# A change to a kernel

A Trainium2 kernel in Tile for eight cores. Each change is traced through the code before it is run; then its result is given, and at the end why.

## The reference

~~~python
import jax, jax.numpy as jnp
from jax import lax
import numpy as np
D_MODEL = 1024
BATCH = 1
SEQ = 512
DEPTH = 1
GRID_W = 64
CTX_LEN = 256
N_HEADS = 4
D_KEY = D_MODEL // 2
D_VAL = D_MODEL
HEAD_K = D_KEY // N_HEADS
HEAD_V = D_VAL // N_HEADS
DECAY_RANK = 16
DECAY_TAU = 16.0
CHUNK = 64
D_CONV = D_MODEL
CONV_W = 3
D_FF = ((-(-8 * D_MODEL // 3)) + 255) // 256 * 256
EPS = 1e-6
IN_SPLITS = (D_KEY, D_KEY, D_VAL, D_VAL, 2 * DECAY_RANK, D_CONV, D_CONV, D_CONV, D_MODEL, D_MODEL)
N_IN = sum(IN_SPLITS)
kernel_name = "hybrid_gla_shortconv_dit_block"
def rmsnorm(x, g):
    xf = x.astype(jnp.float32)
    y = xf * lax.rsqrt(jnp.mean(xf * xf, axis=-1, keepdims=True) + EPS)
    return (y * g.astype(jnp.float32)).astype(x.dtype)
def modulate(h, shift, scale):
    return h * (1.0 + scale[:, None, :]) + shift[:, None, :]
def gla_chunked(q, k, v, log_a, s0):
    Bn, H, T, K = q.shape
    V = v.shape[-1]
    N = T // CHUNK
    f = lambda t: t.astype(jnp.float32).reshape(Bn, H, N, CHUNK, t.shape[-1])
    q, k, v, log_a = f(q), f(k), f(v), f(log_a)
    q = q * (K ** -0.5)
    b = jnp.cumsum(log_a, axis=3)
    b_mid = b[:, :, :, CHUNK // 2 - 1:CHUNK // 2, :]
    b_last = b[:, :, :, CHUNK - 1:, :]
    causal = jnp.tril(jnp.ones((CHUNK, CHUNK), dtype=bool))
    scores = jnp.einsum('bhnik,bhnjk->bhnij', q * jnp.exp(b - b_mid), k * jnp.exp(b_mid - b))
    scores = jnp.where(causal, scores, 0.0)
    o_intra = jnp.einsum('bhnij,bhnjv->bhniv', scores, v)
    kv = jnp.einsum('bhnjk,bhnjv->nbhkv', k * jnp.exp(b_last - b), v)
    decay = jnp.moveaxis(jnp.exp(b_last[:, :, :, 0, :]), 2, 0)
    def step(s, inp):
        d, kv_n = inp
        return d[..., None] * s + kv_n, s
    s_final, s_before = lax.scan(step, s0.astype(jnp.float32), (decay, kv))
    o_inter = jnp.einsum('bhnik,nbhkv->bhniv', q * jnp.exp(b), s_before)
    return (o_intra + o_inter).reshape(Bn, H, T, V), s_final
def gla_bidir(q, k, v, la_f, la_b, s0_f, s0_b):
    o_f, s_f = gla_chunked(q, k, v, la_f, s0_f)
    flip = lambda t: jnp.flip(t, axis=2)
    o_b, s_b = gla_chunked(flip(q), flip(k), flip(v), flip(la_b), s0_b)
    return o_f + flip(o_b), s_f, s_b
def project(h, w_in, w_dec_up, b_dec):
    Bn, T, _ = h.shape
    z = h @ w_in
    q, k, v, g, dd, cb, cc, ch, ga, gb = jnp.split(z, np.cumsum(IN_SPLITS)[:-1].tolist(), axis=-1)
    dd = dd.reshape(Bn, T, 2, DECAY_RANK)
    zd = jnp.einsum('btdr,drk->dbtk', dd, w_dec_up) + b_dec[:, None, None, :]
    log_a = jax.nn.log_sigmoid(zd.astype(jnp.float32)) / DECAY_TAU
    heads = lambda t, hd: t.reshape(Bn, T, N_HEADS, hd).transpose(0, 2, 1, 3)
    return (heads(q, HEAD_K), heads(k, HEAD_K), heads(v, HEAD_V), g,
            heads(log_a[0], HEAD_K), heads(log_a[1], HEAD_K), cb, cc, ch, ga, gb)
def seq_conv(u, w):
    pad = CONV_W // 2
    T = u.shape[1]
    up = jnp.pad(u, ((0, 0), (pad, pad), (0, 0)))
    y = up[:, 0:T] * w[0]
    for j in range(1, CONV_W):
        y = y + up[:, j:j + T] * w[j]
    return y
def merge_branches(o, g, cb, cc, ch, ga, gb, rows, g_head, w_gla_out, w_conv, w_conv_out, w_mix_out):
    Bn, H, T, V = o.shape
    o = rmsnorm(o, g_head).transpose(0, 2, 1, 3).reshape(Bn, T, H * V).astype(g.dtype)
    y_gla = (o * jax.nn.silu(g)) @ w_gla_out
    u = cc * ch
    if rows is None:
        uc = seq_conv(u, w_conv)
    else:
        uc = seq_conv(u.reshape(Bn * rows, T // rows, -1), w_conv).reshape(Bn, T, -1)
    y_conv = (cb * uc) @ w_conv_out
    merged = jax.nn.sigmoid(ga) * y_gla + jax.nn.sigmoid(gb) * y_conv
    return merged @ w_mix_out
def swiglu(h, w_in, w_out):
    a, b = jnp.split(h @ w_in, 2, axis=-1)
    return (jax.nn.silu(a) * b) @ w_out
def setup_float32(seed: int = 0) -> dict:
    key = jax.random.key(0)
    ks = jax.random.split(key, 20)
    nrm = lambda k, shape, s: jax.random.normal(k, shape, jnp.float32) * s
    return {
        "x": nrm(ks[0], (BATCH, SEQ, D_MODEL), 1.0),
        "c": nrm(ks[1], (BATCH, D_MODEL), 1.0),
        "ctx": nrm(ks[2], (BATCH, CTX_LEN, D_MODEL), 1.0),
        "c_ctx": nrm(ks[3], (D_MODEL,), 1.0),
        "w_ada": nrm(ks[4], (DEPTH, D_MODEL, 6 * D_MODEL), 0.5 * D_MODEL ** -0.5),
        "b_ada": nrm(ks[5], (DEPTH, 6 * D_MODEL), 0.01),
        "g_mix": 1.0 + nrm(ks[6], (DEPTH, D_MODEL), 0.02),
        "w_in": nrm(ks[7], (DEPTH, D_MODEL, N_IN), D_MODEL ** -0.5),
        "w_dec_up": nrm(ks[8], (DEPTH, 2, DECAY_RANK, D_KEY), DECAY_RANK ** -0.5),
        "b_dec": nrm(ks[9], (DEPTH, 2, D_KEY), 0.1),
        "g_head": 1.0 + nrm(ks[10], (DEPTH, HEAD_V), 0.02),
        "w_gla_out": nrm(ks[11], (DEPTH, D_VAL, D_MODEL), D_VAL ** -0.5),
        "w_conv": nrm(ks[12], (DEPTH, CONV_W, D_CONV), CONV_W ** -0.5),
        "w_conv_out": nrm(ks[13], (DEPTH, D_CONV, D_MODEL), D_CONV ** -0.5),
        "w_mix_out": nrm(ks[14], (DEPTH, D_MODEL, D_MODEL), D_MODEL ** -0.5),
        "g_ffn": 1.0 + nrm(ks[15], (DEPTH, D_MODEL), 0.02),
        "w_ffn_in": nrm(ks[16], (DEPTH, D_MODEL, 2 * D_FF), D_MODEL ** -0.5),
        "w_ffn_out": nrm(ks[17], (DEPTH, D_FF, D_MODEL), D_FF ** -0.5),
        "g_final": 1.0 + nrm(ks[18], (D_MODEL,), 0.02),
    }
def reference_float32(x, c, ctx, c_ctx, w_ada, b_ada, g_mix, w_in, w_dec_up, b_dec, g_head, w_gla_out,
              w_conv, w_conv_out, w_mix_out, g_ffn, w_ffn_in, w_ffn_out, g_final):
    rows = x.shape[1] // GRID_W
    bc = ctx.shape[0]
    zeros_state = jnp.zeros((bc, N_HEADS, HEAD_K, HEAD_V), jnp.float32)
    for l in range(DEPTH):
        last = l == DEPTH - 1
        mod_lat = jnp.split(jax.nn.silu(c) @ w_ada[l] + b_ada[l], 6, axis=-1)
        mod_ctx = jnp.split(jax.nn.silu(c_ctx)[None, :] @ w_ada[l] + b_ada[l], 6, axis=-1)
        sh1, sc1, gt1, sh2, sc2, gt2 = mod_lat
        sh1c, sc1c, gt1c, sh2c, sc2c, gt2c = mod_ctx
        pl = project(modulate(rmsnorm(x, g_mix[l]), sh1, sc1), w_in[l], w_dec_up[l], b_dec[l])
        pc = project(modulate(rmsnorm(ctx, g_mix[l]), sh1c, sc1c), w_in[l], w_dec_up[l], b_dec[l])
        o_c, s_cf, s_cb = gla_bidir(pc[0], pc[1], pc[2], pc[4], pc[5], zeros_state, zeros_state)
        o_l, _, _ = gla_bidir(pl[0], pl[1], pl[2], pl[4], pl[5], s_cf, s_cb)
        mix_l = merge_branches(o_l, pl[3], pl[6], pl[7], pl[8], pl[9], pl[10], rows, g_head[l],
                               w_gla_out[l], w_conv[l], w_conv_out[l], w_mix_out[l])
        x = x + gt1[:, None, :] * mix_l
        if not last:
            mix_c = merge_branches(o_c, pc[3], pc[6], pc[7], pc[8], pc[9], pc[10], None, g_head[l],
                                   w_gla_out[l], w_conv[l], w_conv_out[l], w_mix_out[l])
            ctx = ctx + gt1c[:, None, :] * mix_c
        x = x + gt2[:, None, :] * swiglu(modulate(rmsnorm(x, g_ffn[l]), sh2, sc2), w_ffn_in[l], w_ffn_out[l])
        if not last:
            ctx = ctx + gt2c[:, None, :] * swiglu(modulate(rmsnorm(ctx, g_ffn[l]), sh2c, sc2c),
                                                  w_ffn_in[l], w_ffn_out[l])
    return rmsnorm(x, g_final)
_drawn_inputs = setup_float32
def setup_float32(seed=0):
    import zlib
    import numpy as np
    out = dict(_drawn_inputs(seed))
    spreads = {}
    factors = {'ctx': 14.554,
     'c_ctx': 22.611,
     'b_ada': 4.45,
     'g_mix': 6.622,
     'w_dec_up': 3.214,
     'b_dec': 64.0,
     'g_head': 176.717,
     'g_ffn': 64.0,
     'g_final': 23.818}
    for name, (base, spread) in spreads.items():
        noise = np.random.default_rng([zlib.crc32(name.encode()), seed]).standard_normal(out[name].shape)
        drawn = base * np.exp(spread * noise) if base else spread * noise
        out[name] = __import__('jax').numpy.asarray(drawn.astype(out[name].dtype))
    for name, factor in factors.items():
        out[name] = (out[name] * factor).astype(out[name].dtype)
    return out
def setup_inputs():
    return {k: jnp.asarray(v).astype(jnp.bfloat16) for k, v in setup_float32(0).items()}
def reference(**inputs):
    out = reference_float32(**{k: v.astype(jnp.float32) for k, v in inputs.items()})
    return jax.tree.map(lambda v: v.astype(jnp.bfloat16), out)
~~~

## The kernel

This version passes the check below.

~~~python
from contextlib import ExitStack
from concourse import mybir
import concourse.bass as bass
ACT = mybir.ActivationFunctionType
ALU = mybir.AluOpType
ENG = mybir.EngineType
BF = mybir.dt.bfloat16
F32 = mybir.dt.float32
U16 = mybir.dt.uint16
EPS = 1e-6
CORES = ("core_a", "core_b", "hbm")
HEAD = ("core_a", "core_b")
def input_shard_spec():
    return {
        "w_dec_up": (None, None, None, HEAD),
        "b_dec": (None, None, HEAD),
        "g_head": (None, "hbm"),
        "w_conv": (None, None, CORES),
        "w_gla_out": (None, None, CORES),
        "w_conv_out": (None, None, CORES),
        "w_mix_out": (None, None, CORES),
        "w_ffn_out": (None, CORES, None),
        "g_final": (("core_b", "hbm"),),
    }
def kernel(tc, ins, outs):
    nc = tc.nc
    out = outs[0]
    V, A, P, TE, SP = nc.vector, nc.scalar, nc.gpsimd, nc.tensor, nc.sync
    pid = SP.partition_id()
    pid_v = V.partition_id()
    pid_a = A.partition_id()
    with ExitStack() as es:
        sb = es.enter_context(tc.sbuf_pool(name="sb", bufs=1))
        ps = es.enter_context(tc.psum_pool(name="ps", bufs=1))
        TAGS = {"ot": "xs", "w1s": "xn", "pt": "hT", "on0": "wada1", "on1": "xc",
                "fa00": "ek0", "fa01": "eq0", "fa02": "ek1", "fa10": "eq1", "fa11": "wc", "fa12": "ekk1",
                "ccs": "ek0", "t1": "eq0", "u": "ek1", "uc": "eq1", "tga": "ekk1", "tgb": "ekk2", "gs": "sp",
                "chs": "wc", "u0": "wc", "rB0": "Sall0", "rB1": "Sall1"}
        def T(name, shape, dt=BF):
            return sb.tile(shape, dt, name=name, tag=TAGS.get(name, name))
        def PSUM(tag, n):
            def mk(name, shape=(128, 512), dt=F32):
                return ps.tile(list(shape), dt, name=name, tag=tag, bufs=n)
            return mk
        PA, PB, PC = PSUM("A", 4), PSUM("B", 2), PSUM("C", 2)
        mod1g = T("mod1g", [128, 8, 4], F32)
        mod2g = T("mod2g", [128, 8, 4], F32)
        convg = [T(f"convg{i}", [128, 8, 256]) for i in range(2)]
        ogg = [T(f"ogg{i}", [128, 8, 256]) for i in range(2)]
        ssg = [T(f"ssg{i}", [128, 8, 2], F32) for i in range(2)]
        mgg = [T(f"mgg{i}", [128, 8, 256]) for i in range(2)]
        x1g = [T(f"x1g{i}", [128, 8, 256]) for i in range(2)]
        s1g = [T(f"s1g{i}", [128, 8, 2], F32) for i in range(2)]
        fssg = [T(f"fssg{i}", [128, 8, 1], F32) for i in range(2)]
        pg, fing = ogg, mgg
        shared = [mod1g, mod2g, *convg, *ogg, *ssg, *mgg, *x1g, *s1g, *fssg]
        cc = es.enter_context(
            tc.collective(replica_groups=[list(range(8))], shared_outs=[t[:] for t in shared], sems=len(shared) + 4)
        )
        sems = iter(cc.sems)
        es.enter_context(tc.manual_schedule(engines={ENG.PE, ENG.Activation, ENG.DVE, ENG.Pool, ENG.SP}))
        def gather(dst, src, pat="R p f -> S p R f", kind="repeat"):
            sem = next(sems)
            inc = cc.remote_dma_broadcast_einops(dst[:], src, remote_sem=sem, **{kind: pat})
            cc.wait_inc(sem, inc, acquire=[dst[:]])
        def ld(t, ap, eng=SP):
            eng.dma_start(out=t, in_=ap)
        nhalf = T("nhalf", [128, 8], F32)
        P.memset(nhalf[:], -0.5)
        def rpow(o, i, eps, n):
            t = T("rp_" + str(len(rp_n)), [128, 8], F32)
            rp_n.append(0)
            P.tensor_scalar(t[:, 0:n], i, eps, None, ALU.add)
            P.tensor_tensor(o, t[:, 0:n], nhalf[:, 0:n], ALU.pow)
        rp_n = []
        par1 = T("par1", [16, 128])
        par2 = T("par2", [128, 128])
        wada1 = T("wada1", [128, 8, 256])
        xs = T("xs", [128, 4, 1024])
        xc = T("xc", [128, 2, 1024])
        wup32 = T("wup32", [32, 256])
        bd = T("bd", [1, 256])
        ld(par1[0:8, :], ins["c"][0, :].rearrange("(k p) -> k p", p=128), A)
        ld(par1[8:16, :], ins["c_ctx"][:].rearrange("(k p) -> k p", p=128), A)
        PROW = {"gmix": 0, "bada": 8, "gffn": 56, "ghead": 64, "wconv": 65}
        NPAR = 68
        ld(par2[0:8, :], ins["g_mix"][0, :].rearrange("(k p) -> k p", p=128), A)
        ld(par2[8:56, :], ins["b_ada"][0, :].rearrange("(k p) -> k p", p=128), A)
        for tt in range(2):
            ld(xs[:, tt, :], ins["x"][0, tt * 128:(tt + 1) * 128, :])
        ld(wada1[:], ins["w_ada"][0, :, bass.ds(pid * 256, 256)].rearrange("(k p) n -> p k n", p=128))
        ld(par2[56:64, :], ins["g_ffn"][0, :].rearrange("(k p) -> k p", p=128))
        ld(par2[64:65, :], ins["g_head"][:, :])
        ld(par2[65:68, :], ins["w_conv"][0, :, :])
        for tt in range(2, 4):
            ld(xs[:, tt, :], ins["x"][0, tt * 128:(tt + 1) * 128, :])
        ld(xc[:], ins["ctx"][0, :, :].rearrange("(t p) n -> p t n", p=128))
        ident = T("ident", [128, 128])
        ones = T("ones", [128, 128])
        masks = T("masks", [128, 2, 64])
        inc = [T(f"inc{d}", [128, 2, 64]) for d in range(2)]
        Md = [T(f"Md{d}", [128, 2, 64]) for d in range(2)]
        Mu = [T(f"Mu{d}", [128, 128]) for d in range(2)]
        V.memset(ident[:], 0.0)
        V.memset(wup32[:], 0.0)
        V.memset(ones[:], 1.0)
        V.memset(masks[:], 1.0)
        for d in range(2):
            V.memset(inc[d][:], 0.0)
            for hf in range(2):
                V.memset(inc[d][64 * hf:64 * hf + 64, hf, :], 1.0)
            V.memset(Mu[d][:], 1.0)
        P.affine_select(out=ident[:], in_=ident[:], pattern=[[-1, 128]], compare_op=ALU.not_equal,
                        fill=1.0, base=0, channel_multiplier=1)
        for d in range(2):
            pt_, cm_ = (1, -1) if d == 0 else (-1, 1)
            for hf in range(2):
                sl = slice(64 * hf, 64 * hf + 64)
                P.affine_select(out=inc[d][sl, hf, :], in_=inc[d][sl, hf, :], pattern=[[pt_, 64]],
                                compare_op=ALU.is_ge, fill=0.0, base=0, channel_multiplier=cm_)
                P.affine_select(out=masks[sl, d, :], in_=masks[sl, d, :], pattern=[[pt_, 64]],
                                compare_op=ALU.is_ge, fill=0.0, base=0, channel_multiplier=cm_)
            P.affine_select(out=Mu[d][:], in_=Mu[d][:], pattern=[[-pt_, 128]], compare_op=ALU.is_gt, fill=0.0,
                            base=0, channel_multiplier=-cm_)
        rep = T("rep", [32, 4, 32])
        V.tensor_copy(rep[:], ident[0:32, 0:32].unsqueeze(1).to_broadcast([32, 4, 32]))
        for d in range(2):
            V.tensor_copy(Md[d][:], inc[d][:])
            for hf in range(2):
                sub = slice(64 * hf + 32 * d, 64 * hf + 32 * d + 32)
                V.tensor_scalar(Md[d][sub, hf, :], Md[d][sub, hf, :], -1.0, None, ALU.add)
                V.memset(Md[d][sub, hf, 31 + d:32 + d], 1.0)
        for d in range(2):
            ld(wup32[16 * d:16 * d + 16, 128 * d:128 * d + 128], ins["w_dec_up"][0, d, :, :])
        ld(bd[:], ins["b_dec"][:, :, :].rearrange("o d k -> o (d k)"))
        w_in = ins["w_in"]
        w_q = T("w_q", [128, 8, 128])
        w_dd = T("w_dd", [128, 8, 32])
        ld(w_dd[:], w_in[0, :, 3072:3104].rearrange("(k p) n -> p k n", p=128))
        def win(t, start, n=128):
            ld(t, w_in[0, :, bass.ds(start, n)].rearrange("(k p) n -> p k n", p=128))
            return t
        hd = (pid // 2) * 128
        w_kv = T("w_kv", [128, 8, 256])
        cp = PC("cp", [128, 16], BF)
        TE.transpose(cp[:], par1[:], ident[0:16, 0:16])
        cth = T("cth", [128, 16], F32)
        cs = T("cs", [128, 2, 8])
        A.activation(cth[:], cp[:], ACT.Tanh, scale=0.5)
        V.scalar_tensor_tensor(cs[:].rearrange("p a b -> p (a b)"), cth[:], 1.0, cp[:], ALU.add, ALU.mult)
        warm = T("warm", [128, 1], F32)
        junk = T("junk", [128, 256])
        ssx = T("ssx", [128, 6], F32)
        rx = T("rx", [128, 6], F32)
        xn = T("xn", [128, 6, 1024])
        xtp = [PA(f"xtp{j}", [128, 2, 512], BF) for j in range(4)]
        xcp = []
        def srct(i):
            return xs[:, i, :] if i < 4 else xc[:, i - 4, :]
        def stat(i):
            A.activation(xn[:, i, :], srct(i), ACT.Square, accum_out=ssx[:, i:i + 1])
            rpow(rx[:, i:i + 1], ssx[:, i:i + 1], 1024.0 * EPS, 1)
        def norm(i):
            V.tensor_scalar(xn[:, i, :], srct(i), rx[:, i:i + 1], 32.0, ALU.mult, ALU.mult)
        def trans(i):
            for k in range(8):
                dst = xtp[k // 2][:, k % 2, i * 128:(i + 1) * 128] if i < 4 else xcp[k // 4][:, k % 4, (i - 4) * 128:(i - 3) * 128]
                TE.transpose(dst, xn[:, i, k * 128:(k + 1) * 128], ident[:])
        def heat(n):
            hp = PC("heat")
            for _ in range(n):
                TE.matmul(hp[:], lhsT=ident[:], rhs=xs[:, 0, 0:512], start=True, stop=True)
        wup = T("wup", [128, 256])
        pcol = T("pcol", [128, NPAR], F32)
        def col(name, i=0, n=1):
            return pcol[:, PROW[name] + i:PROW[name] + i + n]
        stat(0)
        stat(1)
        stat(2)
        norm(0)
        norm(1)
        heat(4)
        trans(0)
        m1p = PC("m1p", [128, 2, 2])
        for t in range(2):
            for k in range(8):
                TE.matmul(m1p[:, t, :], lhsT=wada1[:, k, t * 128:(t + 1) * 128], rhs=cs[:, :, k], start=(k == 0), stop=(k == 7))
        m1s = T("m1s", [128, 4], F32)
        V.tensor_scalar(m1s[:], m1p[:].rearrange("p a b -> p (a b)"), 0.5, None, ALU.mult)
        gather(mod1g, m1s[:])
        P.memset(w_kv[0:1, 0, 0:1], 0.0)
        stat(3)
        trans(1)
        pp = PC("pp", [128, 128], BF)
        TE.transpose(pp[:, 0:NPAR], par2[0:NPAR, :], ident[0:NPAR, 0:NPAR])
        heat(1)
        norm(2)
        trans(2)
        V.tensor_copy(pcol[:], pp[:, 0:NPAR])
        b1p = T("b1p", [128, 8], F32)
        V.tensor_scalar(b1p[:], col("bada", 8, 8), 1.0, None, ALU.add)
        norm(3)
        trans(3)
        wupp = PC("wupp", [128, 256])
        TE.matmul(wupp[:], lhsT=rep[:].rearrange("p a b -> p (a b)"), rhs=wup32[:], start=True, stop=True)
        m1v = mod1g[:].rearrange("p r (t c) -> p (r t) c", c=2)
        Am = T("Am", [128, 8, 2], F32)
        Bm = T("Bm", [128, 8, 2], F32)
        V.tensor_tensor(Am[:], m1v[:, 8:16, :], b1p[:].unsqueeze(2).to_broadcast([128, 8, 2]), ALU.add)
        V.tensor_tensor(Am[:], Am[:], col("gmix", 0, 8).unsqueeze(2).to_broadcast([128, 8, 2]), ALU.mult)
        V.tensor_tensor(Bm[:], m1v[:, 0:8, :], col("bada", 0, 8).unsqueeze(2).to_broadcast([128, 8, 2]), ALU.add)
        heat(2)
        win(w_kv[:, :, 0:128], hd + 512)
        win(w_q[:], hd)
        win(w_kv[:, :, 128:256], pid * 128 + 1024)
        ws = {}
        for name, c0 in (("g", 2048), ("cc", 4128), ("ch", 5152), ("cb", 3104), ("ga", 6176), ("gb", 7200)):
            ws[name] = T("w_" + name, [128, 8, 128])
            win(ws[name][:], pid * 128 + c0)
            if name == "cb":
                wada2 = T("wada2", [128, 8, 512])
                ld(wada2[:], ins["w_ada"][0, :, bass.ds(pid * 512 + 2048, 512)].rearrange("(k p) n -> p k n", p=128))
        xown = T("xown", [128, 4, 128])
        ld(xown[:], ins["x"][0, :, bass.ds(pid * 128, 128)].rearrange("(t p) n -> p t n", p=128))
        wo = {}
        for name in ("w_conv_out", "w_gla_out", "w_mix_out"):
            wo[name] = T("s_" + name, [128, 8, 128])
            ld(wo[name][:], ins[name][0, :, :].rearrange("(k p) n -> p k n", p=128))
        w1 = T("w1", [128, 8, 2, 352])
        for half in range(2):
            ld(w1[:, :, half, :], ins["w_ffn_in"][0, :, bass.ds(pid * 352 + 2816 * half, 352)].rearrange("(k p) n -> p k n", p=128))
        xcp.extend(PB(f"xcp{j}", [128, 4, 256], BF) for j in range(2))
        stat(5)
        stat(4)
        hT = T("hT", [128, 8, 512])
        hc = T("hc", [128, 8, 256])
        def hT_evac(k, eng):
            pin = xtp[k // 2][:, k % 2, :]
            if eng is V:
                V.tensor_scalar(hT[:, k, :], pin, Am[:, k, 0:1], Bm[:, k, 0:1], ALU.mult, ALU.add)
            else:
                A.activation(hT[:, k, :], pin, ACT.Identity, scale=Am[:, k, 0:1], bias=Bm[:, k, 0:1])
        for k in (0, 1, 4):
            hT_evac(k, V)
        for k in (6, 7, 5):
            hT_evac(k, A)
        norm(5)
        for k in (2, 3):
            hT_evac(k, V)
        norm(4)
        V.tensor_copy(wup[:], wupp[:])
        A.activation(warm[:], ones[:, 0:1], ACT.Softplus)
        def proj(pt, w, rhs, ks=range(8)):
            for k in ks:
                TE.matmul(pt[:], lhsT=w[:, k, :], rhs=rhs[:, k, :], start=(k == 0), stop=(k == 7))
        dds = T("dds", [128, 768])
        def dd_proj(p, h):
            for i, k in enumerate((0, 1, 5, 2, 6, 3, 4, 7)):
                j = i % 4
                TE.matmul(p[32 * j:32 * j + 32, :], lhsT=w_dd[:, k, :], rhs=h[:, k, :], start=(i < 4), stop=(i >= 4))
        sp = T("sp", [128, 6, 2, 128])
        bdr = bd[:].unsqueeze(1).to_broadcast([1, 2, 256])
        def zp_mm(j, mk):
            zp = mk(f"zp{j}", [128, 2, 256])
            TE.matmul(zp[:], lhsT=ones[0:1, :], rhs=bdr, start=True, stop=False)
            for t in range(2):
                tok = (2 * j + t) * 128
                TE.matmul(zp[:, t, :], lhsT=dds[:, tok:tok + 128], rhs=wup[:], start=False, stop=(t == 1))
            A.activation(sp[:, 2 * j:2 * j + 2, :, :].rearrange("p t d k -> p (t d k)"), zp[:].rearrange("p t n -> p (t n)"),
                         ACT.Softplus, scale=-1.0)
        I16 = 1.0 / 16.0
        ddp = PC("ddp")
        kp = PA("kp")
        vp = PA("vp", [128, 4, 128])
        kvc = PA("kvc", [128, 512])
        qp = PA("qp")
        DD = (0, 1, 6, 4, 7, 2, 5, 3)
        kps = iter(DD)
        def kp_mm():
            k = next(kps)
            TE.matmul(kp[:], lhsT=w_kv[:, k, 0:128], rhs=hT[:, k, :], start=(k == 0), stop=(k == 3))
        for _ in range(3):
            kp_mm()
        trans(5)
        for _ in range(4):
            kp_mm()
        trans(4)
        for i, k in enumerate(DD):
            j = i % 4
            TE.matmul(ddp[32 * j:32 * j + 32, :], lhsT=w_dd[:, k, :], rhs=hT[:, k, :], start=(i < 4), stop=(i >= 4))
        kp_mm()
        proj(qp, w_q, hT, range(0, 1))
        def hc_evac(k, eng):
            pin = xcp[k // 4][:, k % 4, :]
            if eng is V:
                V.tensor_scalar(hc[:, k, :], pin, Am[:, k, 1:2], Bm[:, k, 1:2], ALU.mult, ALU.add)
            else:
                A.activation(hc[:, k, :], pin, ACT.Identity, scale=Am[:, k, 1:2], bias=Bm[:, k, 1:2])
        for k in (0, 1):
            hc_evac(k, A)
        A.copy(dds[:, 256:768], ddp[:])
        for k in (4, 5, 6, 7, 2, 3):
            hc_evac(k, V)
        zp_mm(1, PC)
        ddc = vp[:, 0:2, :].rearrange("p t n -> p (t n)")
        for i, k in enumerate((4, 5, 6, 7, 0, 1, 2, 3)):
            j = i % 4
            TE.matmul(ddc[32 * j:32 * j + 32, :], lhsT=w_dd[:, k, :], rhs=hc[:, k, :], start=(i < 4), stop=(i >= 4))
        zp_mm(2, PC)
        V.tensor_copy(dds[:, 0:256], ddc)
        kcp = kvc[:, 0:256]
        def kc_mm(ks):
            for k in ks:
                TE.matmul(kcp, lhsT=w_kv[:, k, 0:128], rhs=hc[:, k, :], start=(k == 0), stop=(k == 7))
        zp_mm(0, PC)
        A.activation(warm[:], ones[:, 0:1], ACT.Exp)
        dfp = []
        for d in range(2):
            p = PB(f"df{d}", [128, 4, 128])
            for t in range(4):
                TE.matmul(p[:, t, :], lhsT=sp[:, 2 + t, d, :], rhs=Md[d][:].rearrange("p a b -> p (a b)"), start=True, stop=True)
            dfp.append(p)
        ek = [T(f"ek{d}", [128, 512], F32) for d in range(2)]
        eq = [T(f"eq{d}", [128, 512], F32) for d in range(2)]
        emid = [T(f"emid{d}", [128, 8], F32) for d in range(2)]
        edec = [T(f"edec{d}", [128, 8], F32) for d in range(2)]
        ke = [T(f"ke{d}", [128, 8, 64]) for d in range(2)]
        kk = [T(f"kk{d}", [128, 8, 64]) for d in range(2)]
        qe = [T(f"qe{d}", [128, 8, 64]) for d in range(2)]
        qi = [T(f"qi{d}", [128, 8, 64]) for d in range(2)]
        wc = T("wc", [128, 2, 256], F32)
        kkc = T("kkc", [128, 2, 256])
        vs = T("vs", [128, 6, 128])
        sT = T("sT", [128, 2, 4, 128])
        P.memset(sT[:], 0.0)
        kkT = T("kkT", [128, 2, 6, 128])
        def flat(t):
            return t[:].rearrange("p n c -> p (n c)")
        def v_proj(p, h, n):
            for t in range(n):
                for k in range(8):
                    TE.matmul(p[:, t, :], lhsT=h[:, k, t * 128:(t + 1) * 128], rhs=w_kv[:, k, 128:256], start=(k == 0), stop=(k == 7))
        kc_mm(range(8))
        ctp = PC("ctp", [128, 2, 2, 128])
        for d in range(2):
            for t in range(2):
                more = t == d
                TE.matmul(ctp[:, d, t, :], lhsT=sp[:, t, d, :], rhs=Mu[d][:], start=True, stop=not more)
                if more:
                    TE.matmul(ctp[:, d, t, :], lhsT=sp[:, 1 - t, d, :], rhs=ones[:], start=False, stop=True)
        vcp = kvc[:, 256:512].rearrange("p (t n) -> p t n", t=2)
        v_proj(vcp, hc, 2)
        v_proj(vp, hT, 4)
        lo, hi = slice(0, 32), slice(32, 64)
        for d in range(2):
            eqv = eq[d][:].rearrange("p (n c) -> p n c", c=64)
            ekv = ek[d][:].rearrange("p (n c) -> p n c", c=64)
            mc, oc = (31, 63) if d == 0 else (32, 0)
            A.activation(eq[d][:], flat(dfp[d]), ACT.Exp, scale=-I16)
            A.activation(ek[d][:], flat(dfp[d]), ACT.Exp, scale=I16)
            V.memset(ekv[:, :, mc:mc + 1], 1.0)
            V.tensor_tensor(flat(ke[d]), kp[:], ek[d][:], ALU.mult)
            P.tensor_tensor(kk[d][:], ke[d][:], eqv[:, :, oc:oc + 1].to_broadcast([128, 8, 64]), ALU.mult)
        A.activation(wc[:].rearrange("p a b -> p (a b)"), ctp[:].rearrange("p d t n -> p (d t n)"), ACT.Exp, scale=-I16)
        V.tensor_tensor(kkc[:], kcp.unsqueeze(1).to_broadcast([128, 2, 256]), wc[:], ALU.mult)
        for d in range(2):
            eqv = eq[d][:].rearrange("p (n c) -> p n c", c=64)
            mc, oc = (31, 63) if d == 0 else (32, 0)
            V.tensor_copy(emid[d][:], eqv[:, :, mc])
            V.tensor_tensor(edec[d][:], eqv[:, :, mc], eqv[:, :, oc], ALU.mult)
        A.copy(vs[:, 0:2, :], vcp)
        A.copy(vs[:, 2:6, :], vp[:])
        def kk_T(d):
            kt = PB(f"kTp{d}", [128, 4, 128], BF)
            for t in range(4):
                TE.transpose(kt[:, t, :], kk[d][:, 2 * t:2 * t + 2, :].rearrange("p n c -> p (n c)"), ident[:])
            return kt
        kt0 = kk_T(0)
        A.copy(kkT[:, 0, 2:6, :], kt0[:])
        proj(qp, w_q, hT, range(1, 2))
        kTc = PC("kTc", [128, 2, 2, 128], BF)
        for d in range(2):
            for t in range(2):
                TE.transpose(kTc[:, d, t, :], kkc[:, d, t * 128:(t + 1) * 128], ident[:])
        V.tensor_copy(kkT[:, :, 0:2, :], kTc[:])
        proj(qp, w_q, hT, range(2, 4))
        kt1 = kk_T(1)
        Sall = [T(f"Sall{d}", [128, 8, 128], F32) for d in range(2)]
        Sb = [T(f"Sb{d}", [128, 8, 128]) for d in range(2)]
        s0p = PC("s0p", [128, 2, 128])
        for d in range(2):
            for t in range(2):
                TE.matmul(s0p[:, d, :], lhsT=kkT[:, d, t, :], rhs=vs[:, t, :], start=(t == 0), stop=(t == 1))
        proj(qp, w_q, hT, range(4, 8))
        for d in range(2):
            mc = 31 + d
            V.memset(eq[d][:].rearrange("p (n c) -> p n c", c=64)[:, :, mc:mc + 1], 1.0)
            V.scalar_tensor_tensor(flat(qe[d]), qp[:], 128.0 ** -0.5, eq[d][:], ALU.mult, ALU.mult)
        for d in range(2):
            P.tensor_tensor(qi[d][:], qe[d][:], emid[d][:].unsqueeze(2).to_broadcast([128, 8, 64]), ALU.mult)
        A.copy(kkT[:, 1, 2:6, :], kt1[:])
        for d in range(2):
            A.copy(Sall[d][:, 0, :], s0p[:, d, :])
        kvt = {}
        kv00 = PA("kv00", [128, 4, 128])
        gp = PA("gp")
        kv01 = PA("kv01", [128, 4, 128])
        kvps = [[kv00, kv01], [PB(f"kv1{hf}", [128, 4, 128]) for hf in range(2)]]
        def kv_mm(d, prs):
            for pr in prs:
                for hf in range(2):
                    n = 2 * pr + hf
                    sl = slice(64 * hf, 64 * hf + 64)
                    TE.matmul(kvps[d][hf][:, pr, :], lhsT=kkT[sl, d, 2 + pr, :], rhs=vs[sl, 2 + pr, :], start=True, stop=True)
                    kvt[(d, n if d == 0 else 7 - n)] = kvps[d][hf][:, pr, :]
        kv_mm(0, range(4))
        kv_mm(1, (3, 2, 1, 0))
        proj(gp, ws["g"], hT, range(0, 4))
        A.activation(warm[:], ones[:, 0:1], ACT.Silu)
        def state(d, steps):
            for step in steps:
                n = step if d == 0 else 7 - step
                V.scalar_tensor_tensor(Sall[d][:, step + 1, :], Sall[d][:, step, :], edec[d][:, n:n + 1], kvt[(d, step)], ALU.mult, ALU.add)
        scp = [PC(f"scp{d}", [128, 4, 2, 64]) for d in range(2)]
        for d in range(2):
            qa = hi if d == 0 else lo
            for pr in range(4):
                TE.matmul(scp[d][:, pr, :, qa], lhsT=ke[d][:, 2 * pr:2 * pr + 2, :].rearrange("p a b -> p (a b)"), rhs=qe[d][:, 2 * pr:2 * pr + 2, qa],
                          start=True, stop=True)
        for d in range(2):
            qb, o0 = (lo, 0) if d == 0 else (hi, 32)
            for n in range(8):
                b = 64 * (n % 2)
                TE.matmul(scp[d][b + o0:b + o0 + 32, n // 2, n % 2, qb], lhsT=ke[d][:, n, qb], rhs=qe[d][:, n, qb], start=True, stop=True)
        proj(gp, ws["g"], hT, range(4, 8))
        sg = T("sg", [128, 512], F32)
        ccs = T("ccs", [128, 512], F32)
        def select(d):
            qa, qb = (hi, lo) if d == 0 else (lo, hi)
            o0 = 32 * d
            for hf in range(2):
                b = 64 * hf
                for rows, q in ((slice(b, b + 64), qa), (slice(b + o0, b + o0 + 32), qb)):
                    nr = rows.stop - rows.start
                    V.copy_predicated(sT[rows, d, :, b + q.start:b + q.stop], masks[rows, d, q].unsqueeze(1).to_broadcast([nr, 4, 32]).bitcast(U16),
                                      scp[d][rows, :, hf, q])
        for hf in range(2):
            b = 64 * hf
            for rows, q in ((slice(b, b + 64), hi), (slice(b, b + 32), lo)):
                A.copy(sT[rows, 0, :, b + q.start:b + q.stop], scp[0][rows, :, hf, q])
            for rows, q in ((slice(b + 32, b + 64), hi), (slice(b, b + 32), lo)):
                tri = sT[rows, 0, :, b + q.start:b + q.stop]
                P.affine_select(out=tri, in_=tri, pattern=[[0, 4], [1, 32]], compare_op=ALU.is_ge, fill=0.0,
                                base=0, channel_multiplier=-1)
        def states(steps):
            for step in steps:
                for d in range(2):
                    state(d, (step,))
        states(range(4))
        for d in range(2):
            A.copy(Sb[d][:, 0:4, :], Sall[d][:, 0:4, :])
        A.activation(sg[:], gp[:], ACT.Silu)
        states(range(4, 7))
        for d in range(2):
            A.copy(Sb[d][:, 4:8, :], Sall[d][:, 4:8, :])
        ccp = PA("ccp")
        proj(ccp, ws["cc"], hT)
        m2p = PB("m2p", [128, 4])
        for t in range(4):
            for k in range(8):
                TE.matmul(m2p[:, t:t + 1], lhsT=wada2[:, k, t * 128:(t + 1) * 128], rhs=cs[:, 0, k:k + 1], start=(k == 0), stop=(k == 7))
        select(1)
        m2s = T("m2s", [128, 4], F32)
        V.tensor_scalar(m2s[:], m2p[:], 0.5, None, ALU.mult)
        gh16 = T("gh16", [128, 1], F32)
        V.tensor_scalar(gh16[:], col("ghead"), 16.0, None, ALU.mult)
        og = [T(f"og{i}", [128, 256]) for i in range(2)]
        osq = [T(f"osq{i}", [128, 256]) for i in range(2)]
        for h2 in range(2):
            op = PC(f"op{h2}", [128, 4, 64])
            for n in range(4 * h2, 4 * h2 + 4):
                i = n - 4 * h2
                for d in range(2):
                    TE.matmul(op[:, i, :], lhsT=Sb[d][:, n if d == 0 else 7 - n, :], rhs=qi[d][:, n, :], start=(i == 0 and d == 0), stop=False)
            for j in range(2):
                pr = 2 * h2 + j
                for d in range(2):
                    TE.matmul(op[:, 2 * j:2 * j + 2, :], lhsT=vs[:, 2 + pr, :], rhs=sT[:, d, pr, :], start=False, stop=(j == 1 and d == 1))
            opf = flat(op)
            V.scalar_tensor_tensor(og[h2][:], opf, gh16[:], sg[:, h2 * 256:(h2 + 1) * 256], ALU.mult, ALU.mult)
            gather(ogg[h2], og[h2][:])
            A.activation(osq[h2][:], opf, ACT.Square)
        A.copy(ccs[:], ccp[:])
        chp = PA("chp")
        proj(chp, ws["ch"], hT, range(3))
        for h2 in range(2):
            ssp = PB(f"ssp{h2}", [128, 2])
            for t in range(2):
                TE.matmul(ssp[:, t:t + 1], lhsT=osq[h2][:, t * 128:(t + 1) * 128], rhs=ones[:, 0:1], start=True, stop=True)
            ssr = T(f"ssr{h2}", [128, 2], F32)
            V.tensor_scalar(ssr[:], ssp[:], 128.0 * EPS, None, ALU.add)
            gather(ssg[h2], ssr[:])
        gather(mod2g, m2s[:])
        proj(chp, ws["ch"], hT, range(3, 8))
        identf = T("identf", [128, 128], F32)
        V.tensor_scalar(identf[:], ident[:], 32.0, None, ALU.mult)
        rhs_ = {}
        def rpre(i):
            hs = T(f"hs{i}", [128, 4, 2], F32)
            rh = T(f"rh{i}", [128, 4, 2])
            sv = ssg[i][:].rearrange("p (h v) t -> p h v t", v=2)
            V.tensor_tensor(hs[:], sv[:, :, 0, :], sv[:, :, 1, :], ALU.add)
            P.tensor_tensor(rh[:].rearrange("p a b -> p (a b)"), hs[:].rearrange("p a b -> p (a b)"), nhalf[:], ALU.pow)
            rhs_[i] = rh
        u = T("u", [128, 8, 64], F32)
        uc = T("uc", [128, 8, 64], F32)
        V.tensor_tensor(flat(u), chp[:], ccs[:], ALU.mult)
        V.tensor_scalar(flat(uc), flat(u), col("wconv", 1), None, ALU.mult)
        V.scalar_tensor_tensor(uc[:, :, 1:64], u[:, :, 0:63], col("wconv", 0), uc[:, :, 1:64], ALU.mult, ALU.add)
        rpre(0)
        rpre(1)
        V.scalar_tensor_tensor(uc[:, :, 0:63], u[:, :, 1:64], col("wconv", 2), uc[:, :, 0:63], ALU.mult, ALU.add)
        cbp = PA("cbp")
        proj(cbp, ws["cb"], hT)
        cm = [T(f"cm{i}", [128, 256]) for i in range(2)]
        tg = {}
        for name in ("ga", "gb"):
            tg[name] = T("t" + name, [128, 512], F32)
        def gate(name, i):
            p = PA(f"{name}p{i}", [128, 256])
            sl = slice(256 * i, 256 * i + 256)
            for k in range(8):
                TE.matmul(p[:], lhsT=ws[name][:, k, :], rhs=hT[:, k, sl], start=(k == 0), stop=(k == 7))
            A.activation(tg[name][:, sl], p[:], ACT.Tanh, scale=0.5)
        t1 = T("t1", [128, 512], F32)
        mgb = [T(f"mgb{i}", [128, 256]) for i in range(2)]
        rpbs = {}
        def rspread(i):
            rB = T(f"rB{i}", [128, 4, 256])
            for hh in range(2):
                rp = PB(f"rp{i}{hh}", [128, 2, 2, 128])
                for j in range(2):
                    for t in range(2):
                        TE.matmul(rp[:, j, t, :], lhsT=rhs_[i][:, 2 * hh + j, t:t + 1].to_broadcast([128, 128]), rhs=ident[:], start=True, stop=True)
                A.copy(rB[:, 2 * hh:2 * hh + 2, :], rp[:].rearrange("p j t n -> p j (t n)"))
            return rB
        def onorm(i, rB, eng, hs):
            for h in hs:
                eng.tensor_tensor(on[i][:, 2 * h:2 * h + 2, :], ogg[i][:, 2 * h:2 * h + 2, :],
                                  rB[:, h, :].unsqueeze(1).to_broadcast([128, 2, 256]), ALU.mult)
        on = [T(f"on{i}", [128, 8, 256]) for i in range(2)]
        def y_conv(i):
            sl = slice(256 * i, 256 * i + 256)
            ycp = PA(f"ycp{i}", [128, 256])
            for k in range(8):
                TE.matmul(ycp[:], lhsT=wo["w_conv_out"][:, k, :], rhs=convg[i][:, k, :], start=(k == 0), stop=(k == 7))
            V.scalar_tensor_tensor(t1[:, sl], tg["gb"][:, sl], 1.0, ycp[:], ALU.add, ALU.mult)
        def y_gla(i, on):
            sl = slice(256 * i, 256 * i + 256)
            ygp = PA(f"ygp{i}", [128, 256])
            proj(ygp, wo["w_gla_out"], on)
            mg = T(f"mg{i}", [128, 256], F32)
            V.scalar_tensor_tensor(mg[:], tg["ga"][:, sl], 1.0, ygp[:], ALU.add, ALU.mult)
            return mg
        def merge(i, mg):
            sl = slice(256 * i, 256 * i + 256)
            V.tensor_tensor(mgb[i][:], mg[:], t1[:, sl], ALU.add)
            gather(mgg[i], mgb[i][:])
        MT = [(0, 128), (128, 256), (256, 352)]
        w1s = T("w1s", [128, 8, 2, 352])
        gs = T("gs", [128, 2, 512])
        def scale_w1(ks):
            for k in ks:
                if k < 5:
                    V.tensor_scalar(w1s[:, k, :, :], w1[:, k, :, :], A2[:, k:k + 1], None, ALU.mult)
                else:
                    A.mul(w1s[:, k, :, :], w1[:, k, :, :], A2[:, k:k + 1])
        def scale_w2(ms):
            for m in ms:
                n = MT[m][1] - MT[m][0]
                V.tensor_tensor(w2[0:n, m, :], w2[0:n, m, :], gs[0:n, :, :].rearrange("p a b -> p (a b)"), ALU.mult)
        gate("ga", 0)
        for i in range(2):
            V.tensor_tensor(cm[i][:], cbp[:, 256 * i:256 * i + 256], flat(uc)[:, 256 * i:256 * i + 256], ALU.mult)
            gather(convg[i], cm[i][:])
        m2 = T("m2", [128, 32], F32)
        V.tensor_tensor(m2[:], mod2g[:].rearrange("p r t -> p (r t)"), col("bada", 16, 32), ALU.add)
        gt1 = T("gt1", [128, 1], F32)
        A.mul(gt1[:], m2[:, bass.ds(pid_a, 1)], 0.5)
        sh2b = T("sh2b", [128, 8])
        V.tensor_copy(sh2b[:], m2[:, 8:16])
        gt2b = T("gt2b", [128, 8])
        V.tensor_copy(gt2b[:], m2[:, 24:32])
        A2 = T("A2", [128, 8], F32)
        V.scalar_tensor_tensor(A2[:], m2[:, 16:24], 1.0, col("gffn", 0, 8), ALU.add, ALU.mult)
        w2 = T("w2", [128, 3, 1024])
        V.memset(w2[0:1, 0, 0:1], 0.0)
        ld(w2[:, 0:2, :], ins["w_ffn_out"][0, 0:256, :].rearrange("(k p) n -> p k n", p=128))
        ld(w2[0:96, 2, :], ins["w_ffn_out"][0, 256:352, :])
        gfin = T("gfin", [128, 256])
        ld(gfin[:], ins["g_final"][:].partition_broadcast(128))
        gate("ga", 1)
        rB0 = rspread(0)
        onorm(0, rB0, V, range(4))
        gate("gb", 0)
        rB1 = rspread(1)
        onorm(1, rB1, V, (0, 1))
        onorm(1, rB1, P, (2, 3))
        mg0 = y_gla(0, on[0])
        y_conv(0)
        merge(0, mg0)
        xop = PC("xop", [128, 4, 128], BF)
        for t in range(4):
            TE.transpose(xop[:, t, :], xown[:, t, :], ident[:])
        gate("gb", 1)
        xoT = T("xoT", [128, 512])
        A.copy(xoT[:], flat(xop))
        scale_w1((5, 0))
        y_conv(1)
        scale_w1((1, 2, 6, 7))
        x1s, xqs = [], []
        for i in range(2):
            x1s.append(T(f"x1_{i}", [128, 256]))
            xqs.append(T(f"xq{i}", [128, 256]))
        def mix(i):
            mxp = PA(f"mxp{i}", [128, 256])
            proj(mxp, wo["w_mix_out"], mgg[i])
            V.scalar_tensor_tensor(x1s[i][:], mxp[:], gt1[:], xoT[:, 256 * i:256 * i + 256], ALU.mult, ALU.add)
            A.activation(xqs[i][:], x1s[i][:], ACT.Square)
        def mix_ss(i):
            s1p = PC(f"s1p{i}", [128, 2])
            for t in range(2):
                TE.matmul(s1p[:, t:t + 1], lhsT=xqs[i][:, t * 128:(t + 1) * 128], rhs=ones[:, 0:1], start=True, stop=True)
            s1r = T(f"s1r{i}", [128, 2], F32)
            V.tensor_scalar(s1r[:], s1p[:], 128.0 * EPS, None, ALU.add)
            gather(s1g[i], s1r[:])
        for hh in range(2):
            gr = PB(f"gr{hh}", [128, 4, 128])
            for j in range(4):
                TE.matmul(gr[:, j, :], lhsT=gt2b[:, 4 * hh + j:4 * hh + j + 1].to_broadcast([128, 128]), rhs=ident[:], start=True, stop=True)
            A.copy(gs[:, hh, :], flat(gr))
        bfp = PC("bfp", [128, 2, 3])
        def bfp_mm(half):
            for m, (a, b) in enumerate(MT):
                for k in range(8):
                    TE.matmul(bfp[0:b - a, half, m:m + 1], lhsT=w1[:, k, half, a:b], rhs=sh2b[:, k:k + 1], start=(k == 0), stop=(k == 7))
        bfp_mm(0)
        mix(0)
        gather(x1g[0], x1s[0][:])
        mg1 = y_gla(1, on[1])
        merge(1, mg1)
        mix_ss(0)
        scale_w1((3, 4))
        bfp_mm(1)
        heat(3)
        bf = T("bf", [128, 2, 3], F32)
        A.copy(bf[:, :, 0:2], bfp[:, :, 0:2])
        A.copy(bf[0:96, :, 2:3], bfp[0:96, :, 2:3])
        scale_w2((0, 1))
        f = T("f", [128, 3, 512])
        r1s, x1o = {}, {}
        rrs = {}
        def ffn_norm_a(i):
            s1 = T(f"s1_{i}", [128, 2], F32)
            V.tensor_reduce(s1[:], s1g[i][:].rearrange("p r t -> p t r"), axis=mybir.AxisListType.X, op=ALU.add)
            rrs[i] = T(f"rr{i}", [128, 2], F32)
            P.tensor_tensor(rrs[i][:], s1[:], nhalf[:, 0:2], ALU.pow)
        def ffn_norm_b(i):
            r1p = PC(f"r1p{i}", [128, 2, 128])
            for t in range(2):
                TE.matmul(r1p[:, t, :], lhsT=rrs[i][:, t:t + 1].to_broadcast([128, 128]), rhs=identf[:], start=True, stop=True)
            r1s[i] = T(f"r1_{i}", [128, 256], F32)
            A.copy(r1s[i][:], flat(r1p))
        def ffn_own(i):
            x1o[i] = T(f"x1o{i}", [128, 2, 128])
            V.tensor_copy(x1o[i][:], x1g[i][:, bass.ds((pid_v % 4) * 2, 2), bass.ds((pid_v // 4) * 128, 128)])
        def ffn1_mm(i, m):
            a, b = MT[m]
            fp = PA(f"fp{i}{m}", [128, 2, 256])
            for half in range(2):
                for k in range(8):
                    TE.matmul(fp[0:b - a, half, :], lhsT=w1s[:, k, half, a:b], rhs=x1g[i][:, k, :], start=(k == 0), stop=(k == 7))
            return fp
        def ffn1_act(i, m, fp):
            sl = slice(256 * i, 256 * i + 256)
            a, b = MT[m]
            n = b - a
            fa = T(f"fa{i}{m}", [128, 2, 256], F32)
            V.tensor_tensor(fa[0:n], fp[0:n], r1s[i][0:n, :].unsqueeze(1).to_broadcast([n, 2, 256]), ALU.mult)
            fs = T(f"fs{i}{m}", [128, 256])
            A.activation(fs[0:n], fa[0:n, 0, :], ACT.Silu, bias=bf[0:n, 0, m:m + 1])
            V.scalar_tensor_tensor(f[0:n, m, sl], fa[0:n, 1, :], bf[0:n, 1, m:m + 1], fs[0:n], ALU.add, ALU.mult)
        def ffn1_split(i, m):
            sl = slice(256 * i, 256 * i + 256)
            a, b = MT[m]
            n = b - a
            fa = T(f"fa{i}{m}", [128, 2, 256], F32)
            fs = T(f"fs{i}{m}", [128, 256])
            for half in range(2):
                fp = PA(f"fp{i}{m}{half}", [128, 256])
                for k in range(8):
                    TE.matmul(fp[0:n, :], lhsT=w1s[:, k, half, a:b], rhs=x1g[i][:, k, :], start=(k == 0), stop=(k == 7))
                V.tensor_tensor(fa[0:n, half, :], fp[0:n, :], r1s[i][0:n, :], ALU.mult)
                if half == 0:
                    A.activation(fs[0:n], fa[0:n, 0, :], ACT.Silu, bias=bf[0:n, 0, m:m + 1])
            V.scalar_tensor_tensor(f[0:n, m, sl], fa[0:n, 1, :], bf[0:n, 1, m:m + 1], fs[0:n], ALU.add, ALU.mult)
        def ffn1(i, m):
            ffn1_act(i, m, ffn1_mm(i, m))
        pt = T("pt", [128, 2, 8, 256])
        blk = [(t, ch) for t in range(2) for ch in range(2)]
        def ffn2_alloc(i):
            return [(PA if t == 0 else PC)(f"pp{i}{t}{ch}") for t, ch in blk]
        def ffn2_mm(i, pps, m):
            n = MT[m][1] - MT[m][0]
            for (t, ch), pp2 in zip(blk, pps):
                tok = 256 * i + 128 * t
                TE.matmul(pp2[:], lhsT=f[0:n, m, tok:tok + 128], rhs=w2[0:n, m, ch * 512:(ch + 1) * 512], start=(m == 0), stop=(m == 2))
        def ffn2_out(i, pps):
            for (t, ch), pp2 in zip(blk, pps):
                dst = pt[:, i, 4 * t + 2 * ch:4 * t + 2 * ch + 2, :].rearrange("p a b -> p (a b)")
                if ch == 0:
                    A.copy(dst, pp2[:])
                else:
                    V.tensor_copy(dst, pp2[:])
            gather(pg[i], pt[:, i, :, :], pat="R p S f -> S p R f", kind="rearrange")
        def total_mm(i):
            xf = PB(f"xf{i}", [128, 256])
            for j in range(2):
                TE.matmul(xf[:, j * 128:(j + 1) * 128], lhsT=x1o[i][:, j, :], rhs=ident[:], start=(j == 0), stop=False)
            for s in range(8):
                TE.matmul(xf[:], lhsT=ident[:], rhs=pg[i][:, s, :], start=False, stop=(s == 7))
            return xf
        def total(i, xf):
            xg = T(f"xg{i}", [128, 256])
            fss = T(f"fss{i}", [128, 1], F32)
            A.activation(junk[:], xf[:], ACT.Square, accum_out=fss[:])
            V.scalar_tensor_tensor(xg[:], xf[:], 32.0, gfin[:], ALU.mult, ALU.mult)
            gather(fssg[i], fss[:])
            gather(fing[i], xg[:])
        ot = T("ot", [128, 4, 1024])
        rfs = {}
        def final_a(i):
            fs2 = T(f"fs2{i}", [128, 2], F32)
            V.tensor_reduce(fs2[:], fssg[i][:].rearrange("p (t c) o -> p t (c o)", c=4), axis=mybir.AxisListType.X, op=ALU.add)
            rfs[i] = T(f"rf{i}", [128, 2], F32)
            rpow(rfs[i][:], fs2[:], 1024.0 * EPS, 2)
        def final_b(i):
            rf = rfs[i]
            for t in range(2):
                tt = 2 * i + t
                src_ = fing[i][:, 4 * t:4 * t + 4, :].rearrange("p a b -> p (a b)")
                if t == 0:
                    V.tensor_scalar(ot[:, tt, :], src_, rf[:, t:t + 1], None, ALU.mult)
                else:
                    A.mul(ot[:, tt, 640:1024], src_[:, 640:1024], rf[:, t:t + 1])
                    V.tensor_scalar(ot[:, tt, 0:640], src_[:, 0:640], rf[:, t:t + 1], None, ALU.mult)
                ld(out[0, tt * 128:(tt + 1) * 128, :], ot[:, tt, :], SP if t == 0 else A)
        ffn_norm_a(0)
        fp00 = ffn1_mm(0, 0)
        mix(1)
        gather(x1g[1], x1s[1][:])
        scale_w2((2,))
        ffn_norm_b(0)
        ffn_own(0)
        ffn1_act(0, 0, fp00)
        fp01 = ffn1_mm(0, 1)
        mix_ss(1)
        ffn1_act(0, 1, fp01)
        ffn_norm_a(1)
        ffn1(0, 2)
        ffn_own(1)
        fp10 = ffn1_mm(1, 0)
        ffn_norm_b(1)
        ffn1_act(1, 0, fp10)
        pps0 = ffn2_alloc(0)
        for m in range(3):
            ffn2_mm(0, pps0, m)
        ffn2_out(0, pps0)
        ffn1(1, 1)
        pps1 = ffn2_alloc(1)
        ffn2_mm(1, pps1, 0)
        ffn1_split(1, 2)
        ffn2_mm(1, pps1, 1)
        ffn2_mm(1, pps1, 2)
        ffn2_out(1, pps1)
        xf0 = total_mm(0)
        total(0, xf0)
        heat(4)
        xf1 = total_mm(1)
        final_a(0)
        total(1, xf1)
        final_b(0)
        final_a(1)
        final_b(1)
~~~

## The check

Each version is built for the chip and then run in the instruction-level simulator with its race detector on. The run must end, and the outputs must be finite and agree with the reference within bounds. A version can fail by a data race, a semaphore race, a deadlock, NaN or inf, wrong values, a read of memory that it has not written, or a refusal by the build. The simulator fills memory that was never written with NaN and refuses most reads of bytes that still belong to an earlier tile. Tile gives a tile its slot at its first write; tiles of one tag take their slots in the order in which the code first writes them, while other ready work may be reordered; a deadlock over slots is found when the kernel is built. The race detector takes semaphore waits and drains, with what follows from them, as order. Queue order serves between TensorE's matmuls and transposes, except in the row-tile case below; on another engine it does not order a compute instruction's write after an earlier compute instruction's read, whatever the distance. It also counts as data races, when nothing orders them, two engines on one PSUM bank and 32-partition quadrant, reads included; two matmuls from different row tiles of one tiling mode into one bank and quadrant; and two Pool instructions in which different Q7 cores both read or both write the same 16 partitions, the cores being counted from each operand's start partition. A wait on an engine's compute instruction covers its earlier compute instructions. Most reads of SBUF or PSUM bytes last written under another tensor's name are refused, padding included.

## Change 1, to the kernel above

~~~diff
--- before.py
+++ after.py
@@ -94,7 +94,6 @@
         ld(par2[65:68, :], ins["w_conv"][0, :, :])
         for tt in range(2, 4):
             ld(xs[:, tt, :], ins["x"][0, tt * 128:(tt + 1) * 128, :])
-        ld(xc[:], ins["ctx"][0, :, :].rearrange("(t p) n -> p t n", p=128))
         ident = T("ident", [128, 128])
         ones = T("ones", [128, 128])
         masks = T("masks", [128, 2, 64])
@@ -130,13 +129,9 @@
                 sub = slice(64 * hf + 32 * d, 64 * hf + 32 * d + 32)
                 V.tensor_scalar(Md[d][sub, hf, :], Md[d][sub, hf, :], -1.0, None, ALU.add)
                 V.memset(Md[d][sub, hf, 31 + d:32 + d], 1.0)
-        for d in range(2):
-            ld(wup32[16 * d:16 * d + 16, 128 * d:128 * d + 128], ins["w_dec_up"][0, d, :, :])
-        ld(bd[:], ins["b_dec"][:, :, :].rearrange("o d k -> o (d k)"))
         w_in = ins["w_in"]
         w_q = T("w_q", [128, 8, 128])
         w_dd = T("w_dd", [128, 8, 32])
-        ld(w_dd[:], w_in[0, :, 3072:3104].rearrange("(k p) n -> p k n", p=128))
         def win(t, start, n=128):
             ld(t, w_in[0, :, bass.ds(start, n)].rearrange("(k p) n -> p k n", p=128))
             return t
@@ -160,6 +155,14 @@
         def stat(i):
             A.activation(xn[:, i, :], srct(i), ACT.Square, accum_out=ssx[:, i:i + 1])
             rpow(rx[:, i:i + 1], ssx[:, i:i + 1], 1024.0 * EPS, 1)
+        ssh = T("ssh", [128, 6], F32)
+        def stat_half(i):
+            A.activation(xn[:, i, 0:512], xs[:, i, 0:512], ACT.Square, accum_out=ssx[:, i:i + 1])
+            V.scalar_tensor_tensor(xn[:, i, 512:1024], xs[:, i, 512:1024], 1.0, xs[:, i, 512:1024], ALU.mult, ALU.mult, accum_out=ssh[:, i:i + 1])
+        def stat_end(i):
+            t = T(f"sth{i}", [128, 1], F32)
+            P.tensor_scalar(t[:], ssx[:, i:i + 1], ssh[:, i:i + 1], 1024.0 * EPS, ALU.add, ALU.add)
+            P.tensor_tensor(rx[:, i:i + 1], t[:], nhalf[:, 0:1], ALU.pow)
         def norm(i):
             V.tensor_scalar(xn[:, i, :], srct(i), rx[:, i:i + 1], 32.0, ALU.mult, ALU.mult)
         def trans(i):
@@ -176,11 +179,8 @@
             return pcol[:, PROW[name] + i:PROW[name] + i + n]
         stat(0)
         stat(1)
-        stat(2)
         norm(0)
-        norm(1)
         heat(4)
-        trans(0)
         m1p = PC("m1p", [128, 2, 2])
         for t in range(2):
             for k in range(8):
@@ -188,8 +188,16 @@
         m1s = T("m1s", [128, 4], F32)
         V.tensor_scalar(m1s[:], m1p[:].rearrange("p a b -> p (a b)"), 0.5, None, ALU.mult)
         gather(mod1g, m1s[:])
-        P.memset(w_kv[0:1, 0, 0:1], 0.0)
-        stat(3)
+        P.memset(xc[0:1, 0, 0:1], 0.0)
+        P.memset(xc[0:1, 1, 0:1], 0.0)
+        for tt in (1, 0):
+            ld(xc[:, tt, :], ins["ctx"][0, tt * 128:(tt + 1) * 128, :])
+        norm(1)
+        trans(0)
+        stat_half(2)
+        stat_end(2)
+        stat_half(3)
+        stat_end(3)
         trans(1)
         pp = PC("pp", [128, 128], BF)
         TE.transpose(pp[:, 0:NPAR], par2[0:NPAR, :], ident[0:NPAR, 0:NPAR])
@@ -211,7 +219,11 @@
         V.tensor_tensor(Bm[:], m1v[:, 0:8, :], col("bada", 0, 8).unsqueeze(2).to_broadcast([128, 8, 2]), ALU.add)
         heat(2)
         win(w_kv[:, :, 0:128], hd + 512)
+        ld(w_dd[:], w_in[0, :, 3072:3104].rearrange("(k p) n -> p k n", p=128))
         win(w_q[:], hd)
+        for d in range(2):
+            ld(wup32[16 * d:16 * d + 16, 128 * d:128 * d + 128], ins["w_dec_up"][0, d, :, :])
+        ld(bd[:], ins["b_dec"][:, :, :].rearrange("o d k -> o (d k)"))
         win(w_kv[:, :, 128:256], pid * 128 + 1024)
         ws = {}
         for name, c0 in (("g", 2048), ("cc", 4128), ("ch", 5152), ("cb", 3104), ("ga", 6176), ("gb", 7200)):
~~~

### Trace

1. Hunks in order.
 - Hunk 1 drops the single `xc` load.
 - Hunk 2 drops the early loads of `wup32` (two [16,128] blocks), `bd` and `w_dd`.
 - Hunk 3 adds `ssh` [128,6] F32, `stat_half` and `stat_end` (with `sth2`, `sth3`, [128,1] F32).
 - Hunk 4 drops `stat(2)` and moves `norm(1)` and `trans(0)` down.
 - Hunk 5 drops the `w_kv` memset and `stat(3)`. It adds two one-element memsets on `xc`, two `xc` loads gated by them, `norm(1)`, `trans(0)`, and the half stats for 2 and 3.
 - Hunk 6 re-adds the `w_dd`, `wup32` and `bd` loads among the weight loads after `heat(2)`.

2. Hunk 1 and the first part of hunk 5: `xc`. First write is now `P.memset(xc[0:1, 0, 0:1], 0.0)`, then `ld(xc[:, tt, :], ...)` for tt = 1, 0. Each load covers [128,1024], so together they fill both rows of `xc`. The readers are `stat(5)`, `stat(4)`, `norm(5)` and `norm(4)`, all later in the code, through `srct(i)` with index i-4 = 1, 0. The memset-to-DMA overlap is a tracked write after write. The tag "xc" is shared with `on1`, first written in `onorm(1, ...)`, much later. Could the gate hang? The memset sits on Pool after `gather(mod1g, ...)`, whose input `m1s` depends on `wada1`, `cs` and matmuls, none of which needs `xc`. That closes it.

3. The removed `P.memset(w_kv[0:1, 0, 0:1], 0.0)`. It only delayed the `w_kv` load. `win(w_kv[:, :, 0:128], hd + 512)` and `win(w_kv[:, :, 128:256], pid * 128 + 1024)` write every column; the first reader is `kp_mm`, later. No byte is left unwritten.

4. Hunk 3: `stat_half(2)`. ScalarE writes `xn[:, 2, 0:512]` and `ssx[:, 2:3]`; VectorE writes `xn[:, 2, 512:1024]` and `ssh[:, 2:3]`. These are disjoint bytes. `stat_end` on Pool reads `ssx` column 2 and `ssh` column 2, both written immediately before, and adds 1024·EPS, then `ALU.pow` with `nhalf[:, 0:1]`. The value is (sum + 1024·EPS)^-0.5, equal to what `rpow` forms if the accumulator sums. The Trainium skill does not say how this instruction's accumulator combines its elements; it does say an accumulator output exists on vector operations. The two pointer scalars are one fp32 column `ssh` and an immediate, so the shared-dtype rule is not engaged. Both SBUF inputs of the vector instruction start at partition 0. `norm(2)` then overwrites `xn[:, 2, :]` on VectorE; its overlap with the ScalarE write is ordered anyway through `rx`, which depends on `ssx`.

5. Hunks 4 and 5, PSUM order. Tag C (2 slots) is first written in the order `cp`, heat, `m1p`, `pp`, heat, `wupp`, heat, the same sequence as before; `trans(0)` writes `xtp` in tag A. TE now runs heat(4), `m1p`, then `trans(0)`, which needs `norm(0)`, placed earlier on VectorE. VectorE runs `norm(0)`, `m1s`, `norm(1)`, the halves of 2 and 3, `pcol`, `b1p`, `norm(2)`, `norm(3)`. `m1s` needs `m1p`, which needs `cs`, already computed. `pcol` waits on `pp`, which TE reaches after `trans(1)`, which needs `norm(1)`, earlier on VectorE. No cycle appears.

6. Hunk 6, `w_dd` and `bd`. The first reads are the `ddp` matmuls (`lhsT=w_dd[:, k, :]`) and `zp_mm(1, PC)` (`rhs=bdr`), both below the new loads. Each is wholly written under its own name first. Closed by code position.

7. Hunk 6, `wup32`. Who reads it, and when? The only reader is `TE.matmul(wupp[:], lhsT=rep[:].rearrange("p a b -> p (a b)"), rhs=wup32[:], start=True, stop=True)`, which stands directly after `trans(3)`. The diff leaves it there: hunk 6 opens at old line 211 with the `Bm` line, and old lines 196 to 210 from `heat(1)` to the second `Am` line, the `wupp` lines among them, are unchanged. The following lines are `m1v`, `Am`, `Bm`, `heat(2)`, `win(w_kv...)`, `w_dd`, `w_q`, and only then `ld(wup32[16 * d:...], ins["w_dec_up"]...)`.
 So in code order the matmul precedes the loads. The earlier write of `wup32` is `V.memset(wup32[:], 0.0)`, all 32x256 elements. The dependency tracked is therefore memset to matmul, and then matmul to DMA as a write after a read. The DMA must wait for the matmul.

8. Does anything repair this? `V.tensor_copy(wup[:], wupp[:])` copies `wupp`, and no later line rereads `wup32` or rewrites `wup`. So `wup` is exactly zero on every core. It is no unwritten read, since the memset covers it, no NaN, and no race, because the load is ordered after the read.

9. Size of the effect. In `zp_mm`, the product of `dds` with `wup` contributes 0, leaving z = `b_dec`. The reference adds dd times `w_dec_up`. `w_dec_up` has spread 0.25·3.214 ≈ 0.8; `g_mix` is near 6.6, so dd is around 6 or more, and 16 terms give about 0.8·4·6 ≈ 20 of standard deviation. `b_dec` has spread about 6.4. So log_a becomes the same for every token and differs from the reference by order 1 per token in places (20/16). The decays enter every exponent, the context state and both scans. `o` is normalised per head and scaled by `g_head` near 177, so the change in shape reaches `mix_l`, then x and the output at order one. Rounding-level bounds cannot absorb it. With `b_dec` alone the exponents stay moderate: softplus of up to roughly 20, over 16, over at most 32 steps gives about e^40, inside fp32, so NaN is not expected.

10. Weighing. The zeroed `wup` is certain on every schedule, because code order fixes the dependency. The half-sum accumulator and the gated `xc` loads show no earlier stop; a build refusal of the vector accumulator form is a small remaining chance. The forecast is finite outputs that disagree with the reference, since the decay projection has lost its weight matrix.

Verdict before the run: it gives wrong values (chance of passing: 3 in 100).

### Result

The version gave wrong values.

~~~text
AssertionError: relative error 1.363862e+00 > 2e-2
assert 1.3638622901704571 < 0.02
~~~

## Trying a fix

Step 7, with step 8, already found this fault: the `wupp` matmul reads only the zeros in `wup32`. The message's relative error 1.363862e+00 against 2e-2 is its result. The matmul has to follow the moved loads, which can then stay late.

~~~diff
--- before.py
+++ after.py
@@ -210,6 +210,4 @@
         norm(3)
         trans(3)
-        wupp = PC("wupp", [128, 256])
-        TE.matmul(wupp[:], lhsT=rep[:].rearrange("p a b -> p (a b)"), rhs=wup32[:], start=True, stop=True)
         m1v = mod1g[:].rearrange("p r (t c) -> p (r t) c", c=2)
         Am = T("Am", [128, 8, 2], F32)
@@ -225,4 +223,6 @@
             ld(wup32[16 * d:16 * d + 16, 128 * d:128 * d + 128], ins["w_dec_up"][0, d, :, :])
         ld(bd[:], ins["b_dec"][:, :, :].rearrange("o d k -> o (d k)"))
+        wupp = PC("wupp", [128, 256])
+        TE.matmul(wupp[:], lhsT=rep[:].rearrange("p a b -> p (a b)"), rhs=wup32[:], start=True, stop=True)
         win(w_kv[:, :, 128:256], pid * 128 + 1024)
         ws = {}
~~~

The matmul now reads `wup32` after both loads, and `wup` is copied from it later, before `zp_mm`. Tag C changes order to `pp`, heat, heat, `wupp`, `ddp`; each slot's last reader stands before its next need, and no load ahead of `wup32` waits on the moved matmul. What remains is a hidden fault in the half sums, whose vector accumulator has built and run but whose value the first error could mask. Chance of passing: 90 in 100.

The patched version passed the check.

The run confirms the cause and bears out the forecast: with the `wupp` matmul below the loads the outputs agree, and no fault in the half sums shows. The patched version was not run on a chip. The patch cures the fault and keeps every moved load late. It gives up the matmul's early place: later TensorE work now queues behind the `wup32` loads. Putting only those two loads back above the matmul would also mend it, at the cost of that part of the change.

## Why change 1 failed

The rule is that Tile tracks dependencies in the order in which the code writes the accesses, so a read gets the last write before it. In the kernel before the change, both `wup32` loads stood above the matmul, between it and `V.memset(wup32[:], 0.0)`, so the last write to the 16 by 128 blocks was the loaded weights. A chip would compute the same zeros (not run).

The trace in hindsight. The forecast was right. Step 7 decided it, by finding that the `wupp` matmul stands above the moved loads; steps 8 and 9 carried the zero to finite wrong values.

Step 5 is false in one order: "`pcol`, `b1p`, `norm(2)`, `norm(3)`". In the code `norm(2)` and `trans(2)` come before `V.tensor_copy(pcol[:], pp[:, 0:NPAR])`. No cycle follows from the true order either. Step 4 also counts two pointer scalars in `stat_end`; there is one, the `ssh` column, beside an immediate, so its conclusion stands.

Step 4 left the accumulator's combining open, and step 10 left open a build refusal of that form. The failing version built, and the patched version still uses `stat_half` for tiles 2 and 3 and agrees with the reference within the bounds, which settles both in the simulator.

To carry over. When a load is moved down past other code, find the first reader that needs the loaded bytes and check that the load still precedes it. An earlier memset of the same buffer to zero turns the mistake into silent zeros instead of a refused read.
